# A change to a kernel

A Trainium2 kernel in raw Bass. Each change is traced through the code before it is run; then its result is given, and at the end why.

## The inputs

From the reference program:

~~~python
D_MODEL = 1024
BATCH = 1
SEQ = 512
DEPTH = 2
HEAD_DIM = 64
N_HEADS = D_MODEL // HEAD_DIM
ATTN_DIM = N_HEADS * HEAD_DIM
D_FF = 256 * ((8 * D_MODEL // 3 + 255) // 256)
ROPE_THETA = 10000.0
RMS_EPS = 1e-6
N_A_LAYERS = DEPTH // 2
N_B_LAYERS = DEPTH - N_A_LAYERS
MOBA_BLOCK = 256
MOBA_TOPK = 3
MOBA_Q_CHUNK = 16
DILATED_BRANCHES = ((128, 1), (512, 4), (2048, 16))
N_BRANCHES = len(DILATED_BRANCHES)
N_SUBLAYERS = 3
kernel_name = "yoco_moba_longnet_macaron_adaln"
_drawn_inputs = setup_inputs
def setup_inputs(seed: int = 0) -> dict:
    key = jax.random.key(seed)
    ks = jax.random.split(key, 17)
    D, F = D_MODEL, D_FF
    def w(k, shape, fan_in, gain=1.0):
        return jax.random.normal(k, shape, jnp.float32) * (gain * fan_in ** -0.5)
    def norm_gain(k, shape):
        return 1.0 + 0.05 * jax.random.normal(k, shape, jnp.float32)
    return {
        "x": jax.random.normal(ks[0], (BATCH, SEQ, D), jnp.float32),
        "c": jax.random.normal(ks[1], (BATCH, D), jnp.float32),
        "ada_w": w(ks[2], (DEPTH, D, N_SUBLAYERS * 3 * D), D, 0.5),
        "ada_b": 0.02 * jax.random.normal(ks[3], (DEPTH, N_SUBLAYERS * 3 * D), jnp.float32),
        "norm_g": norm_gain(ks[4], (DEPTH, N_SUBLAYERS, D)),
        "ffn_w_gate": w(ks[5], (DEPTH, 2, D, F), D),
        "ffn_w_up": w(ks[6], (DEPTH, 2, D, F), D),
        "ffn_w_down": w(ks[7], (DEPTH, 2, F, D), F),
        "moba_w_qkv": w(ks[8], (N_A_LAYERS, D, 3 * ATTN_DIM), D),
        "moba_w_o": w(ks[9], (N_A_LAYERS, ATTN_DIM, D), ATTN_DIM),
        "kv_ada_w": w(ks[10], (D, 2 * D), D, 0.5),
        "kv_ada_b": 0.02 * jax.random.normal(ks[11], (2 * D,), jnp.float32),
        "kv_norm_g": norm_gain(ks[12], (D,)),
        "kv_w": w(ks[13], (D, N_BRANCHES * 2 * ATTN_DIM), D),
        "dil_w_q": w(ks[14], (N_B_LAYERS, D, N_BRANCHES * ATTN_DIM), D),
        "dil_w_o": w(ks[15], (N_B_LAYERS, ATTN_DIM, D), ATTN_DIM),
        "final_g": norm_gain(ks[16], (D,)),
    }
def setup_inputs(seed=0):
    import zlib
    import numpy as np
    out = dict(_drawn_inputs(seed))
    spreads = {}
    factors = {'ada_b': 2.789, 'norm_g': 3.48, 'kv_ada_b': 8.0, 'kv_norm_g': 8.0}
    for name, (base, spread) in spreads.items():
        noise = np.random.default_rng([zlib.crc32(name.encode()), seed]).standard_normal(out[name].shape)
        drawn = base * np.exp(spread * noise) if base else spread * noise
        out[name] = __import__('jax').numpy.asarray(drawn.astype(out[name].dtype))
    for name, factor in factors.items():
        out[name] = (out[name] * factor).astype(out[name].dtype)
    return out
~~~

## The kernel

This version passes the check below. Parts that the changes do not touch are left out, as marked.

~~~python
from contextlib import ExitStack
import numpy as np
import concourse.bass as bass
from concourse import mybir
F32 = mybir.dt.float32
F32R = mybir.dt.float32r
BF16 = mybir.dt.bfloat16
ALU = mybir.AluOpType
ACT = mybir.ActivationFunctionType
P = 128
D = 1024
S = 512
# ... lines 13 to 16 left out
KT = D // P
FT = F // P
TT = S // P
G = HEADS // 4
HALF = HD // 2
NB = 3
# ... lines 23 to 30 left out
PHASES = (("ffn0", FFN_UNITS), ("mixA", 24), ("woA", 10), ("ffn1", FFN_UNITS), ("kv", 48),
          ("ffn2", FFN_UNITS), ("mixB", 24), ("woB", 10), ("ffn3", FFN_UNITS))
UNIT0, PAIR0 = {}, {}
_u = _p = 0
for _name, _n in PHASES:
    UNIT0[_name], PAIR0[_name] = _u, _p
    _u += _n
    _p += FT + 4 if _name[:3] == "ffn" else 0 if _name[:2] == "wo" else _n // 2
# ... lines 39 to 62 left out
FIRST_PRE = {"A": 8, "B": 10}
FIRST_SUBSTEPS = {"A": {0: (8,), 1: (9,)} | {step: SUBSTEPS[step] for step in range(2, 14)},
# ... lines 65 to 71 left out
X_FIRST = {"ffn0": 0, "woA": 4, "ffn1": 12, "ffn2": 16, "woB": 20, "ffn3": 28}
OUT_K = 6
OUT_N = OUT_K * P
OUT_PARTS = [(tile, (2 * j, 2 * j + 1)) for tile in range(2, KT) for j in range(OUT_K // 2)]
# ... lines 76 to 83 left out
OUT_BY_POOL = 5
OUT_IN_AHEAD = {"mixA": {10: (0,), 11: (1,), 12: (2,), 13: (3,), 14: (4,)}, "mixB": {11: (0, 1), 12: (2, 3), 13: (4,)}}
TAIL_BANK = {"woA": (0, 1, 2, 3, 4, 6, 5, 0), "woB": (0, 1, 2, 4, 5, 6, 7, 0)}
# ... lines 87 to 93 left out
ROT_LATE = (0, None, 1)
def build(nc, x_t, c_col, ada_first, ada, ada_bias, gains, gate_up, down, mixa_w, kv_w, mixb_w, cos_t, sin_t,
          mask_a, mask_b, ident_in, out):
    with ExitStack() as ctx:
        def sem(name):
            return ctx.enter_context(nc.semaphore(name))
        def sb(stack, name, shape, dt=F32):
            return stack.enter_context(nc.sbuf_tensor(name, shape, dt))
        x = sb(ctx, "x", [P, KT, S])
        h_hi = sb(ctx, "h_hi", [P, KT, S], F32R)
# ... lines 104 to 160 left out
        ps = ctx.enter_context(nc.psum_tensor("ps", [P, 8, 512], F32))
        flat = ps[:].rearrange("p b n -> p (b n)")
        rb = ps[:, 4, :]
        stat = ps[:, 5, 0:TT]
        shift_ps = ps[:, 5, 8:12]
        first_ps = [ps[:, (6, 7, 5)[k % 3], 0:2] for k in range(KT)]
# ... lines 167 to 169 left out
        O_BANK = {"A": 5, "B": 3}
        OT_BANK = {"A": 7, "B": 3}
# ... lines 172 to 174 left out
        dram_q = {"A": scratch("qa", (G, 1, 2, 2, P, S)), "B": scratch("qb", (G, NB, 2, 2, P, S))}
        dram_k = {"A": scratch("ka", (G, 1, 2, 2, P, S)), "B": scratch("kb", (G, NB, 2, 2, P, S))}
        dram_v = {"A": scratch("va", (G, 1, 4, P, TT * 2 * HD)), "B": scratch("vb", (G, NB, 4, P, TT * 2 * HD))}
# ... lines 178 to 202 left out
        xar_done, h_hi_done, h_lo_done = sem("xar_done"), sem("h_hi_done"), sem("h_lo_done")
        rope_done = sem("rope_done")
        q_stored, k_stored, v_stored = sem("q_stored"), sem("k_stored"), sem("v_stored")
        q_direct = sem("q_direct")
        q_landed, k_landed, v_landed = sem("q_landed"), sem("k_landed"), sem("v_landed")
# ... lines 208 to 210 left out
        s_done, negmax_done, exp_done = sem("s_done"), sem("negmax_done"), sem("exp_done")
# ... lines 212 to 214 left out
        ot_done = sem("ot_done")
        att_done = sem("att_done")
        out_in_low = sem("out_in_low")
        h_read = sem("h_read")
# ... lines 219 to 224 left out
        def classes(ap):
            return ap.rearrange("p (c l) -> p c l", c=4)
        def by_class(ap):
            return ap.rearrange("p (l c) -> p c l", c=4)
        def h_count(name):
            order = ("ffn0", "mixA", "woA", "ffn1", "kv", "ffn2", "mixB", "woB", "ffn3")
            return KT * order.index(name)
# ... lines 232 to 238 left out
        def w_dma(sp, u, slot, src, first=False):
# ... lines 240 to 243 left out
        def w_split_hi(act, u, slot, n=UNIT, first=False):
# ... lines 245 to 247 left out
            nc.scalar.copy(w_hi[:, slot, 0:n], w_raw[:, slot, 0:n]).then_inc(w_hi_done, 1)
# ... lines 249 to 256 left out
        def pe_k_tile(bank, slot, k4, in_hi, in_lo, k, last_k):
            for j in range(2):
                cols = slice(k4 * PAIR + j * P, k4 * PAIR + (j + 1) * P)
                mm = three_passes(ps[:, bank + j, :], w_hi[:, slot, cols], w_lo[:, slot, cols],
                                  in_hi[:, k, :], in_lo[:, k, :], k == 0, k == last_k)
            return mm
        def pe_k_tile_v(bank, slot, k4, k, last_k, in_hi=h_hi, in_lo=h_lo):
            cols = slice(k4 * PAIR, (k4 + 1) * PAIR)
            for t in range(TT):
                o = ps[:, bank + t // 2, (t % 2) * PAIR:(t % 2 + 1) * PAIR]
# ... lines 267 to 271 left out
        def pe_keep_busy(n, bank=0):
            for _ in range(n):
                nc.tensor.matmul(ps[:, bank, :], idle[:, 0:P], idle[:], start=True, stop=True)
# ... lines 275 to 300 left out
        def pe_first_pairs(pe):
            for k in range(KT):
# ... lines 303 to 308 left out
                for pair in range(2):
                    for half in range(2):
                        c = (2 * pair + k % 2) * PAIR + half * P
                        mm = three_passes(ps[:, 2 * pair + half, :], w_hi[:, j % 2, c:c + P],
                                          w_lo[:, j % 2, c:c + P], h_hi[:, k, :], h_lo[:, k, :],
# ... lines 314 to 338 left out
        def pe_late_pair(pe, name):
# ... lines 340 to 344 left out
            def rows(ks, halves=(0, 1)):
                for k in ks:
                    pe.wait_ge(late_lo_done, KT * e + k + 1)
                    for j in halves:
                        mm = three_passes(ps[:, j, :], weights(w_hi, k, j), weights(w_lo, k, j),
                                          h_hi[:, k, :], h_lo[:, k, :], k == 0, k == KT - 1)
# ... lines 351 to 401 left out
        def pe_pair(pe, u0, pair, bank, ks, in_hi, in_lo, k_ready=None, between=None):
# ... lines 403 to 415 left out
        def pe_ffn(pe, f):
            name = f"ffn{f}"
            u0, p0, h0 = UNIT0[name], PAIR0[name], h_count(name)
# ... lines 419 to 421 left out
            def body(i, block=None):
                for b in range(2):
                    between = (lambda: pe_ada_sum(pe, block)) if block is not None and b == 0 else None
                    pair = p0 + b - 2 if f == 2 and isinstance(i, int) and i == 0 else i * 2 + p0 + b
                    pe_pair(pe, i * 4 + u0 + 2 * b, pair, 2 * b, FULL_KS, h_hi, h_lo,
# ... lines 427 to 430 left out
            elif f == 0:
# ... lines 432 to 457 left out
        def pe_out_part(pe, name, part):
            tile, ks = part
            if ks[0] == 0:
                out_unit_ready(pe, name, tile)
                if tile < 3:
                    pe.wait_ge(pair_free, PAIR0[name] + (1 if tile < (2 if name == "woA" else 1) else 2))
                else:
                    pe.wait_ge(part_added, (0 if name == "woA" else KT) + tile - 2)
            for k in ks:
                if tile == 0 and k < OUT_BY_POOL:
                    pe.wait_ge(out_in_low, (0 if name == "woA" else OUT_BY_POOL) + k + 1)
                elif tile == 0:
                    pe.wait_ge(h_lo_done, h_count(name) + k + 1)
                cols = slice(k * P, (k + 1) * P)
                mm = three_passes(ps[:, tile % 3, :], w_hi[:, tile % 2, cols], w_lo[:, tile % 2, cols],
                                  h_hi[:, k, :], h_lo[:, k, :], k == 0, k == OUT_K - 1)
            if ks[-1] == OUT_K - 1:
                mm.then_inc(unit_used, 1)
        def pe_out_tail(pe, name, tile, k):
            slot, c = tile // 4, (tile % 4 * 2 + k - OUT_K) * P
            if k == OUT_K:
                if tile % 4 == 0:
                    out_unit_ready(pe, name, 8 + slot)
                if tile == 0:
                    pe.wait_ge(h_lo_done, h_count(name) + OUT_K + 1)
                scored = G * STEPS * (1 if name == "woA" else 2)
                if tile < 3:
                    pe.wait_ge(part_added, (0 if name == "woA" else KT) + (7, 8, 6)[tile])
                elif tile == KT - 1:
                    pe.wait_ge(x_first, X_FIRST[name] + 1)
                elif TAIL_BANK[name][tile] in (6, 7):
                    pe.wait_ge(pt_lo_done, scored)
                elif name == "woB" or tile == 4:
                    pe.wait_ge(negmax_done, scored)
                elif tile == 6:
                    pe.wait_ge(o_done, scored)
            elif tile == 0:
                pe.wait_ge(h_lo_done, h_count(name) + KT)
            mm = three_passes(ps[:, TAIL_BANK[name][tile], :], w_hi[:, slot, c:c + P], w_lo[:, slot, c:c + P],
                              h_hi[:, k, :], h_lo[:, k, :], k == OUT_K, k == KT - 1)
            if k == KT - 1:
                mm.then_inc(unit_used if tile % 4 == 3 else tile_done, 1)
        def pe_kv(pe):
            u0, p0, h0 = UNIT0["kv"], PAIR0["kv"], h_count("kv")
            def h_ready(pe, k):
                pe.wait_ge(h_lo_done, h0 + k + 1)
            def values(i):
                for j in range(4):
# ... lines 506 to 510 left out
                    for k in (2 * j, 2 * j + 1):
                        cols = slice(k % 2 * 2 * PAIR, (k % 2 + 1) * 2 * PAIR)
                        for t in range(TT):
                            tokens = slice(t * P, (t + 1) * P)
                            mm = three_passes(ps[:, V_BANK + t, :], kv_h_hi[:, k, tokens], kv_h_lo[:, k, tokens],
# ... lines 516 to 526 left out
        def pe_mixer(pe, name):
            layer = name[-1]
            is_a = layer == "A"
            nb = 1 if is_a else NB
            u0, p0, h0 = UNIT0[name], PAIR0[name], h_count(name)
# ... lines 532 to 534 left out
            def substep(g, n):
                pair, k = n // KT, n % KT
                unit = n // 4
                first = isinstance(g, int) and g == 0
                second = isinstance(g, int) and g == 1 and n < KT
# ... lines 540 to 542 left out
                if is_a:
# ... lines 544 to 550 left out
                    else:
                        mm = pe_k_tile(bank, unit % 2, k % 4, h_hi, h_lo, k, KT - 1)
                else:
# ... lines 554 to 559 left out
                    for j in range(2):
# ... lines 561 to 564 left out
                        mm = three_passes(ps[:, FIRST_BANKS[unit] if first else unit % 3, :], w_hi[:, unit % 2, cols],
                                          w_lo[:, unit % 2, cols], h_hi[:, kt, :], h_lo[:, kt, :],
# ... lines 567 to 569 left out
                elif n > 20 - 1 and not is_a and isinstance(g, int) and g == G - 1:
                    mm.then_inc(h_read, 1)
            def score(a, s):
                sl, i = (s // 4) % 2, s % 4
                if i == 0:
                    pe.wait_ge(k_landed, a * 512 + 128 * (hd0 + s // 4) + 128)
# ... lines 576 to 603 left out
            def weigh_v(a, s):
                sl, o_ps = (s // 4) % 2, ps[:, O_BANK[layer], 0:2 * HD]
# ... lines 606 to 620 left out
            def transpose_o(a, hp):
                pe.wait_ge(o_done, a * STEPS + st0 + (9 if hp == 0 else 16))
                pe.wait_ge(att_done, a * 2 + 2 * (st0 // STEPS) + hp + 1)
                for t in range(TT):
                    mm = nc.tensor.transpose(ps[:, OT_BANK[layer], t * P:(t + 1) * P],
                                             o_rows[:, t, hp * P:(hp + 1) * P], ident[:])
                mm.then_inc(ot_done, 1)
            def group(g, a, following):
# ... lines 629 to 637 left out
                wo = "wo" + layer
                def early(n):
                    if following is not None:
                        substep(following, n)
                    else:
                        pe_out_part(pe, wo, OUT_AHEAD[n])
# ... lines 644 to 649 left out
                for s in range(STEPS):
# ... lines 651 to 654 left out
                    if s == 15:
                        early(0)
# ... lines 657 to 664 left out
                early(1)
                transpose_p(a, 15)
                weigh_v(a, 14)
                early(2)
                weigh_v(a, 15)
                early(3)
                transpose_o(a, 1)
                if following is None:
                    early(4)
# ... lines 674 to 676 left out
            wo, a = "wo" + layer, G - 1
            for s in range(STEPS):
# ... lines 679 to 682 left out
                for part in subs[:1]:
                    pe_out_part(pe, wo, part)
                if s == 15:
                    pe_out_tail(pe, wo, 0, OUT_K)
                if s >= 1:
                    transpose_p(a, s - 1)
                for part in subs[1:]:
                    pe_out_part(pe, wo, part)
                if s == 15:
                    pe_out_tail(pe, wo, 2, OUT_K)
                if s >= 2:
                    weigh_v(a, s - 2)
            pe_out_tail(pe, wo, 3, OUT_K)
            transpose_p(a, 15)
            weigh_v(a, 14)
            pe_out_tail(pe, wo, 1, OUT_K)
            weigh_v(a, 15)
            pe_out_tail(pe, wo, 4, OUT_K)
            transpose_o(a, 1)
            for tile in (5, 6):
                pe_out_tail(pe, wo, tile, OUT_K)
            for tile in range(KT - 1):
                pe_out_tail(pe, wo, tile, KT - 1)
            for k in (OUT_K, KT - 1):
                pe_out_tail(pe, wo, KT - 1, k)
        def ada_dma(sp, block, k, first=False):
# ... lines 709 to 758 left out
        def mod_store(dve, block):
# ... lines 760 to 763 left out
            at = slice(block, block + 1) if isinstance(block, int) else bass.ds(block, 1)
# ... lines 765 to 793 left out
        def late_high(act, name, n, col_n):
            act.wait_ge(col_ready, col_n)
            nc.scalar.activation(h_hi[:, n, :], x[:, n, :], ACT.Copy, scale=a_col[:, n:n + 1]).then_inc(late_hi_done, 1)
        def late_low(dve, name, n):
            dve.wait_ge(late_hi_done, KT * LATE.index(name) + n + 1)
            nc.vector.scalar_tensor_tensor(out=h_lo[:, n, :], in0=x[:, n, :], scalar=a_col[:, n:n + 1],
                                           in1=h_hi[:, n, :].bitcast(F32), op0=ALU.mult,
# ... lines 801 to 805 left out
        def late_scale(dve, name):
# ... lines 807 to 812 left out
            view = by_class if name == "mixA" else classes
            for j in range(2):
                nc.vector.tensor_tensor(view(scaled[:, j, :]), classes(ps[:, j, :]), classes(factor),
# ... lines 816 to 829 left out
        def dve_norm(dve, name, r, block, gain_row, col_n):
            h0, view = h_count(name), by_class if name == "mixA" else classes
            to_hi, to_lo = (kv_h_hi, kv_h_lo) if name == "kv" else (h_hi, h_lo)
# ... lines 833 to 840 left out
            def low(k):
                dve.wait_ge(h_hi_done, h0 + k + 1)
                nc.vector.scalar_tensor_tensor(out=view(to_lo[:, k, :]), in0=classes(tmp[:, 3 + k % 2, :]),
# ... lines 844 to 860 left out
        def dve_first(dve):
# ... lines 862 to 868 left out
            def low(k):
                dve.wait_ge(h_hi_done, k + 1)
                nc.vector.scalar_tensor_tensor(out=h_lo[:, k, :], in0=tmp[:, 3 + k % 2, :],
                                               scalar=mod[:, 0, k:k + 1], in1=h_hi[:, k, :].bitcast(F32),
# ... lines 873 to 904 left out
            for b in range(2):
                dve.wait_ge(silu_done, b + 1)
                nc.vector.tensor_tensor(prod[:, b, :], ps[:, 2 * b + 1, :], silu_g[:, b, :],
# ... lines 908 to 915 left out
        def act_first(act):
# ... lines 917 to 925 left out
            for k in range(KT):
                act.wait_ge(xar_done, k + 1)
                nc.scalar.activation(h_hi[:, k, :], tmp[:, 3 + k % 2, :], ACT.Identity,
                                     bias=mod[:, 0, k:k + 1]).then_inc(h_hi_done, 1)
# ... lines 930 to 933 left out
            nc.scalar.activation(silu_g[:, 0, :], ps[:, 0, :], ACT.Silu).then_inc(silu_done, 1)
            act.wait_ge(unit_used, 4)
            nc.scalar.activation(silu_g[:, 1, :], ps[:, 2, :], ACT.Silu).then_inc(silu_done, 1)
            w_split_hi(act, 5, 1)
            for b in range(2):
                act.wait_ge(pair_free, b + 3)
                nc.scalar.copy(act_hi[:, b:b + 1, :], prod[:, b:b + 1, :]).then_inc(act_hi_done, 1)
# ... lines 941 to 949 left out
        def next_rows(dve, block, rows):
            h0 = h_count("ffn2")
            def low(k):
                dve.wait_ge(h_hi_done, h0 + k + 1)
                nc.vector.scalar_tensor_tensor(out=h_lo[:, k, :], in0=next_tmp[:, k % 2, :],
                                               scalar=mod[:, block, k:k + 1], in1=h_hi[:, k, :].bitcast(F32),
# ... lines 956 to 965 left out
        def next_high(act, block, rows):
            x0 = KT * NORMS.index("ffn2")
            for k in rows:
                act.wait_ge(xar_done, x0 + k + 1)
                nc.scalar.activation(h_hi[:, k, :], next_tmp[:, k % 2, :], ACT.Identity,
                                     bias=mod[:, block, k:k + 1]).then_inc(h_hi_done, 1)
        def act_norm(act, name, block):
            x0, view = KT * NORMS.index(name), by_class if name == "mixA" else classes
            to_hi = kv_h_hi if name == "kv" else h_hi
            for k in range(KT):
# ... lines 976 to 978 left out
                nc.scalar.activation(view(to_hi[:, k, :]), classes(tmp[:, 3 + k % 2, :]), ACT.Identity,
                                     bias=mod[:, block, k:k + 1]).then_inc(h_hi_done, 1)
# ... lines 981 to 983 left out
            if name in LATE:
                act.wait_ge(xar_done, x0 + KT)
                nc.scalar.copy(late_views(name)[0], rb).then_inc(rb_kept_done, 1)
# ... lines 987 to 1020 left out
        def dve_residual(dve, name, u0, p0, ks, r, res, block, factor, col_n, ada_block=None, late=None):
# ... lines 1022 to 1028 left out
            def body(i, last):
                for b in range(2):
# ... lines 1031 to 1038 left out
                    for j in range(2):
                        n = i * 4 + 2 * b + j
                        nc.vector.scalar_tensor_tensor(
                            out=x[:, bass.ds(n, 1), :], in0=ps[:, 2 * b + j:2 * b + j + 1, :],
# ... lines 1043 to 1057 left out
        def act_ffn(act, f, r_next, late=None):
            name = f"ffn{f}"
            u0, p0 = UNIT0[name], PAIR0[name]
            def body(i, last=False):
                for b in range(2):
# ... lines 1063 to 1065 left out
                    nc.scalar.activation(silu_g[:, b, :], ps[:, 2 * b, :], ACT.Silu).then_inc(silu_done, 1)
# ... lines 1067 to 1069 left out
                    t = slice(t, t + 1) if isinstance(t, int) else bass.ds(t, 1)
                    nc.scalar.copy(act_hi[:, t, :], prod[:, b:b + 1, :]).then_inc(act_hi_done, 1)
# ... lines 1072 to 1079 left out
        def dve_ffn(dve, f, r_next, block, col_n, late=None):
# ... lines 1081 to 1083 left out
            def space_free():
                dve.wait_ge(k_stored, 16 * (4 if f == 1 else 16))
                dve.wait_ge(v_stored, 16 * (4 if f == 1 else 16))
                dve.wait_ge(q_stored, 16 * (16 if f == 3 else 4))
            if f == 3:
                space_free()
            def body(i, q0=None, block=None, summed=None):
                for b in range(2):
                    u, p, t = i * 4 + u0 + 2 * b, i * 2 + p0 + b, i * 2 + b
                    w_split_lo(dve, u + 2, 0)
                    if f in (1, 2) and isinstance(i, int) and 2 * i + b == 2 * f - 2:
# ... lines 1095 to 1101 left out
                    nc.vector.tensor_tensor(prod[:, b, :], ps[:, 2 * b + 1, :], silu_g[:, b, :],
# ... lines 1103 to 1105 left out
                    at = slice(t, t + 1) if isinstance(t, int) else bass.ds(t, 1)
# ... lines 1107 to 1115 left out
            elif f == 0:
# ... lines 1117 to 1131 left out
        def sp_ffn(sp, f):
# ... lines 1133 to 1148 left out
            elif f == 0:
# ... lines 1150 to 1189 left out
        def rope_multiply(dve, x1, x2, rope_n, halves=(0, 1), early=False):
# ... lines 1191 to 1193 left out
            for half in halves:
                for n in (2 * half, 2 * half + 1):
                    src, table = factors[n]
                    op = nc.vector.tensor_tensor(tmp[:, n, :], ps[:, src, :], table[:], ALU.mult)
                if half == 0 and early:
# ... lines 1199 to 1201 left out
        def rope_add(pool, pair, n, late=None, half_n=None):
            if late is not None:
                pool.wait_ge(late_rope, 2 * LATE.index(late) + 1)
            elif half_n is not None:
# ... lines 1206 to 1213 left out
            elif half_n is not None:
# ... lines 1215 to 1217 left out
        def rot_high(act, n, busy, busy_n, late=None):
            if busy is None:
                for half in range(2):
                    act.wait_ge(rope_done, n * 2 + half + 1)
                    op = nc.scalar.copy(rot_buffer(late)[:, 0, half, :], rotated[:, half, :])
# ... lines 1223 to 1226 left out
            nc.scalar.copy(rot_buffer(late)[:, 0], rotated[:]).then_inc(rot_hi_done, 1)
# ... lines 1228 to 1232 left out
        def rot_store(pool, n, dst, dst_sem, late=None):
            st = rot_buffer(late)
            pool.wait_ge(rot_lo_done, n + 1)
            pool.sem_inc(carrier, 1)
            pool.dma_start(dst.rearrange("a h p t -> p a h t"), st.bitcast(F32)).then_inc(dst_sem, 16)
        def v_part(half, part):
            return v_out[:, :, 2 * half:2 * half + 2, part, :].rearrange("p j t d -> p t j d")
        def v_ps(bank, half):
            return ps[:, bank + half, :].rearrange("p (t j d) -> p t j d", t=2, j=4)
        def v_high(act, bank, n, used):
            act.wait_ge(unit_used, used)
            act.wait_ge(v_stored, n * 16)
            for half in range(2):
                nc.scalar.copy(v_part(half, 0), v_ps(bank, half)).then_inc(v_hi_done, 1)
# ... lines 1247 to 1253 left out
        def v_store(pool, pair, dst):
            pool.wait_ge(pair_free, pair + 3)
            pool.sem_inc(carrier, 1)
            pool.dma_start(dst.rearrange("j p n -> p j n"),
# ... lines 1258 to 1262 left out
        def v_both_ps(q, half):
            return ps[:, V_BANK + 2 * half:V_BANK + 2 * half + 2, q * PAIR:(q + 1) * PAIR].rearrange(
                "p t (j d) -> p t j d", j=4)
        def act_kv(act, block):
            u0, n0 = UNIT0["kv"], rope_before("kv") // 2
            def body(i, first=False):
                if first:
                    w_split_hi(act, i * 8 + u0 + 5, 1)
                    rot_high(act, n0, k_stored, 64)
                for j in range(6 if first else 2, 10):
                    w_split_hi(act, i * 8 + u0 + j, j % 2)
                    if j in (4, 6):
                        n = j // 2 - 2
                        rot_high(act, i * 2 + n + n0, k_stored, i * 32 + 16 * n + 64)
                act.wait_ge(unit_used, i * 8 + u0 + 8)
                act.wait_ge(v_stored, i * 32 + 64)
                for half in range(2):
                    for q in range(2):
                        nc.scalar.copy(v_both_part(q, half, 0), v_both_ps(q, half)).then_inc(v_hi_done, 1)
# ... lines 1282 to 1324 left out
        def pool_kv(pool):
            p0 = PAIR0["kv"]
            def body(i, first=False):
                for q in range(2):
                    n = i * 2 + q + rope_before("kv") // 2
                    rope_add(pool, i * 4 + p0 + q, n, "kv" if first and q == 0 else None)
                    rot_store(pool, n, dram_k["B"].rearrange("g b a h p t -> (g b) a h p t")
                              .rearrange("(n q) a h p t -> n q a h p t", q=2)[i, q], k_stored)
# ... lines 1333 to 1364 left out
        def load_rows(sp, tile, dram, a, j, copy, part, landed, n_b=None):
            n_b = dram.shape[1] if n_b is None else n_b
            for half in range(2):
                row = 64 * copy + 32 * half
# ... lines 1369 to 1371 left out
        def head_free(sp, layer, a, j, done):
            if layer == "A" and isinstance(a, int) and a == 0 and j == 0:
                return
            if layer == "B" and isinstance(a, int) and a == 0 and j == 1:
                sp.wait_ge(done, 4 * HEADS)
                return
            sp.wait_ge(done, (a * 4 + (0 if layer == "A" else HEADS) + j - 1) * 4 + 1)
        def load_k(sp, layer, a, j):
            if j == 0:
                sp.wait_ge(k_stored, (a + 1) * 16 if layer == "A" else 16 * 16)
            head_free(sp, layer, a, j, s_done)
            for copy in range(2):
                load_rows(sp, k_hi, dram_k[layer], a, j, copy, 0, k_landed)
                load_rows(sp, k_lo, dram_k[layer], a, j, copy, 1, k_landed)
        def load_v(sp, layer, a, j):
            if j == 0:
                sp.wait_ge(v_stored, (a + 1) * 16 if layer == "A" else 16 * 16)
            head_free(sp, layer, a, j, pv_done)
            nb = 1 if layer == "A" else NB
            sp.dma_start(v_st[:, j % 2, 0:nb].rearrange("p b t a d -> p b (t a d)").bitcast(F32),
                         dram_v[layer][a, :, j].rearrange("b p n -> p b n")).then_inc(v_landed, 16)
        def q_rows(sp, src, n, b, landed):
            sp.wait_ge(rot_lo_done, n + 1)
            for part in range(2):
                for half in range(2):
                    row = 64 * part + 32 * half
                    sp.dma_start(q_st[row:row + 32, 0, b, :].bitcast(F32),
                                 src[0:32, part, half, :].bitcast(F32)).then_inc(landed, 16)
        def load_q(sp, layer, a, j):
            first = isinstance(a, int) and a == 0 and j == 0
            if layer == "A" and first:
                q_rows(sp, rot_st, rope_before("mixA") // 2 + 1, 0, q_landed)
                return
            if layer == "B" and j == 0:
                direct = (1, 2) if first else (2,)
                sp.wait_ge(q_stored, a * 48 + 64 + 48 - 16 * len(direct))
                head_free(sp, layer, a, j, s_done)
                for part in range(2):
                    load_rows(sp, q_st, dram_q[layer], a, j, part, part, q_landed, 3 - len(direct))
                for b in direct:
                    q_rows(sp, rot_buffer(ROT_LATE[b] if first else None),
                           a * 3 + rope_before("mixB") // 2 + b, b, q_direct)
                return
            if j == 0:
# ... lines 1416 to 1421 stand in the diff
        def mixer_bases(name):
            is_a = name[-1] == "A"
            return is_a, 1 if is_a else NB, 0 if is_a else HEADS, 0 if is_a else STEPS * G
        def sp_mixer(sp, name, weights):
            layer, u0 = name[-1], UNIT0[name]
            for j in range(3):
                w_dma(sp, u0 + j, j % 2, weights[j])
            load_tables(sp, name)
            w_dma(sp, u0 + 3, 1, weights[3])
            def group(g, a, gemm, attend):
                def unit(j):
                    if gemm:
                        w_dma(sp, g * 6 + u0 + j, j % 2, weights[g * 6 + j])
                early = not attend and layer == "B"
                loaded = layer == "B" and isinstance(a, int) and a == 0
                if early:
                    load_k(sp, layer, g, 0)
# ... lines 1439 to 1452 stand in the diff
                        load_v(sp, layer, a, j + 1)
                    unit(6 + j)
                if gemm and layer == "A":
                    load_q(sp, layer, g, 0)
                    load_k(sp, layer, g, 0)
                    unit(9)
                    load_v(sp, layer, g, 0)
                elif gemm:
                    if not early:
                        load_k(sp, layer, g, 0)
                        load_v(sp, layer, g, 0)
                    unit(9)
                    load_q(sp, layer, g, 0)
            group(0, None, True, False)
            group(1, 0, True, True)
            with sp.Fori(2, G) as g:
                group(g, g - 1, True, True)
            a = G - 1
            for j, after_q, after_v in ((0, (), (28, 29)), (1, (30,), (31,)), (2, (32,), (33,))):
                load_k(sp, layer, a, j + 1)
                load_q(sp, layer, a, j + 1)
                for n in after_q:
                    w_dma(sp, u0 + n, n % 2, weights[n])
                load_v(sp, layer, a, j + 1)
                for n in after_v:
                    w_dma(sp, u0 + n, n % 2, weights[n])
        def act_mixer(act, name):
            is_a, nb, hd0, st0 = mixer_bases(name)
            u0 = UNIT0[name]
            rope0 = rope_before(name) // 2
            def rot(g, pair):
                first = isinstance(g, int) and g == 0
                if first and pair < 2 or first and not is_a:
                    rot_high(act, rope0 + pair, None, 0, ROT_LATE[pair])
                    return
                if is_a and isinstance(g, int) and g == 1 and pair == 0:
                    act.wait_ge(q_landed, 64)
                    rot_high(act, g * 2, q_stored, 16)
                    return
                if is_a:
                    n, busy, busy_n = g * 2 + pair, (k_stored, q_stored)[pair], g * 16 + 16 * pair
                else:
                    n, busy, busy_n = g * 3 + rope0 + pair, q_stored, g * 48 + 64 + 16 * pair
                    if pair == 0 and not (isinstance(g, int) and g == 0):
# ... lines 1497 to 1504 left out
            def round_pt(a, s):
                w = (s % 4 + 1 if is_a else 6) * P
                act.wait_ge(t_done, a * STEPS + st0 + s + 1)
                nc.scalar.copy(pt_hi[:, s % 2, 0:w], pt_ps[:, 0:w]).then_inc(pt_hi_done, 1)
            def att_copy(a, hp):
                act.wait_ge(ot_done, a * 2 + 2 * (st0 // STEPS) + hp + 1)
                bank, n = OT_BANK[name[-1]], a * 2 + hp
                n = slice(n, n + 1) if isinstance(n, int) else bass.ds(n, 1)
                nc.scalar.copy(att[:, n, :], ps[:, bank:bank + 1, :]).then_inc(att_done, 1)
            def group(g, a, gemm, attend, early):
                def split(j):
                    if gemm:
                        out = isinstance(g, int) and g * 6 + j >= 6 * G
                        w_split_hi(act, g * 6 + u0 + j, j % 2, OUT_N if out else UNIT)
                if not attend:
                    split(5)
                    rot(g, 0)
                    split(6)
                    rot(g, 1)
                    split(7)
                    if is_a:
                        v_high(act, mixa_bank(g, 2), g, g * 6 + u0 + 6)
                        split(8)
                    else:
                        split(8)
                        rot(g, 2)
                    return
                for s in range(STEPS):
                    if s == (12 if is_a else 11):
                        att_copy(a, 0)
                    if s >= 1:
                        round_pt(a, s - 1)
                    exp(a, s)
                    if s in SPLIT_HI:
                        split(SPLIT_HI[s])
                    if gemm and s in ROT_HI[name]:
                        rot(g, ROT_HI[name][s])
                    if gemm and is_a and s == 14:
                        v_high(act, mixa_bank(g, 2), g, g * 6 + u0 + 6)
                    if not early:
                        for k in OUT_IN_AHEAD[name].get(s, ()):
                            act_out_in(act, "wo" + name[-1], k)
# ... lines 1547 to 1555 stand in the diff
            wo, a = "wo" + name[-1], G - 1
            for s in range(STEPS):
                if s == (12 if is_a else 11):
                    att_copy(a, 0)
                if s >= 1:
                    round_pt(a, s - 1)
                exp(a, s)
                for k in OUT_IN.get(s, ()):
                    act_out_in(act, wo, k)
# ... lines 1565 to 1571 stand in the diff
            if name == "woA" and k in (0, 4):
                act.wait_ge(unit_used, UNIT0[name] - (1 if k == 0 else 0))
            elif k < OUT_BY_POOL and k % 2 == 0 and name == "woB":
                act.wait_ge(h_read, k // 2 + 1)
            if k >= OUT_K - 2:
                act.wait_ge(att_done, (0 if name == "woA" else KT) + k + 2)
# ... lines 1578 to 1588 stand in the diff
            act.wait_ge(stat_done, r)
            act.wait_ge(rope_done, 16 if name == "woA" else 64)
            for n in range(KT):
                act.wait_ge(x_first, X_FIRST[name] + n + 1)
                if n >= 3:
                    act.wait_ge(sum_done, n - 2 + 9 * (r - 1))
                nc.scalar.activation(tmp[:, n % 2 if n else 2, :], x[:, n, :], ACT.Square).then_inc(sq_done, 1)
                if n == 3:
                    w_split_hi(act, u0 + 10, 0)
            w_split_hi(act, u0 + 11, 1)
        def pool_out_in(pool, name, k):
            pool.wait_ge(h_hi_done, h_count(name) + k + 1)
            nc.gpsimd.tensor_tensor(classes(h_lo[:, k, :]), out_view(name)(att[:, k, :]),
                                    classes(h_hi[:, k, :].bitcast(F32)),
                                    ALU.subtract).then_inc(out_in_low, 1)
        def dve_out_in(dve, name, k, src=None):
            dve.wait_ge(h_hi_done, h_count(name) + k + 1)
            src = att[:, k, :] if src is None else src
            nc.vector.tensor_tensor(classes(h_lo[:, k, :]), out_view(name)(src),
                                    classes(h_hi[:, k, :].bitcast(F32)),
                                    ALU.subtract).then_inc(h_lo_done, k + 1 if k == OUT_BY_POOL else 1)
        def dve_out_low(dve, name, n):
            w_split_lo(dve, UNIT0[name] + n, n % 2, OUT_N if n < 8 else UNIT)
        def dve_out_add(dve, name, n):
            dve.wait_ge(unit_used, UNIT0[name] + n + 1)
            nc.vector.scalar_tensor_tensor(out=x[:, n, :], in0=ps[:, n % 3, :], scalar=g_col[:, n:n + 1],
                                           in1=x[:, n, :], op0=ALU.mult, op1=ALU.add).then_inc(part_added, 1)
        def dve_out_tail(dve, name, r):
            u0 = UNIT0[name]
            dve_out_in(dve, name, KT - 1, ps[:, OT_BANK[name[-1]], :])
            def add_square(n):
                dve.wait_ge(sq_done, n + 8 * r + 1)
# ... lines 1621 to 1623 left out
            for n in range(KT):
                if n % 4 == 3:
                    dve.wait_ge(unit_used, u0 + 9 + n // 4)
                else:
                    dve.wait_ge(tile_done, (0 if name == "woA" else 6) + n - n // 4 + 1)
                if n == 0:
                    dve.wait_ge(part_added, KT if name == "woA" else 2 * KT)
                nc.vector.scalar_tensor_tensor(out=x[:, n, :], in0=ps[:, TAIL_BANK[name][n], :],
# ... lines 1632 to 1638 left out
        def dve_mixer(dve, name, g_block, col_n, stored):
# ... lines 1640 to 1652 left out
            def o_scale(a, s):
# ... lines 1654 to 1658 left out
                parts = ps[:, O_BANK[name[-1]], 0:2 * HD].rearrange("p (h d) -> p d h", h=2)
                o_sum = ps[:, O_BANK[name[-1]], (2 + s % 2) * HD:(3 + s % 2) * HD]
# ... lines 1661 to 1671 left out
            def read_out(g, pair, half):
# ... lines 1673 to 1675 left out
                elif is_a:
                    bank = mixa_bank(g, pair)
                    rope_multiply(dve, bank, bank + 1, g * 4 + rope0 + 2 * pair, (half,),
                                  isinstance(g, int) and g == 0)
                else:
                    banks = 2 * pair % 3, (2 * pair + 1) % 3
                    if isinstance(g, int) and g == 0:
                        banks = FIRST_BANKS[2 * pair:2 * pair + 2]
                    rope_multiply(dve, *banks, g * 6 + rope0 + 2 * pair, (half,), isinstance(g, int) and g == 0)
            def rot_n(g, pair):
                return g * (2 if is_a else 3) + rope0 // 2 + pair
            def group(g, a, gemm, attend, early):
                def split(j):
                    if gemm:
                        out = isinstance(g, int) and g * 6 + j >= 6 * G
                        w_split_lo(dve, g * 6 + u0 + j, j % 2, OUT_N if out else UNIT)
                if not attend:
                    for pair in range(3):
                        if pair == 0:
# ... lines 1695 to 1700 left out
                            mod_store(dve, stored)
                            split(5)
                            rot_low(dve, rot_n(g, 0), ROT_LATE[0])
# ... lines 1704 to 1713 left out
                            split(8)
                        if pair == 1 or not is_a:
                            rot_low(dve, rot_n(g, pair), ROT_LATE[pair])
                    return
                first = isinstance(g, int) and g == 1
                if first:
                    read_out(g, 0, 0)
                    read_out(g, 0, 1)
                for s in range(STEPS):
                    negated_max(a, s)
                    if s in SPLIT_LO:
                        split(SPLIT_LO[s])
                    halves = READ_OUT[name].get(s, ()) if gemm and not (first and s <= 2) else ()
                    for pair, half in halves[:1]:
                        read_out(g, pair, half)
                    if s >= 1:
                        split_pt(a, s - 1)
                    for pair, half in halves[1:]:
                        read_out(g, pair, half)
                    if s >= 2:
                        o_scale(a, s - 2)
                    if gemm and s in ROT_LO[name]:
                        rot_low(dve, rot_n(g, ROT_LO[name][s]))
                split_pt(a, 15)
                o_scale(a, 14)
                o_scale(a, 15)
                if early:
                    split(8)
            group(0, None, True, False, True)
            groups(dve, is_a, lambda g: group(g, g - 1, True, True, True))
            group(G - 1, G - 2, True, True, False)
            wo, a = "wo" + name[-1], G - 1
# ... lines 1746 to 1754 stand in the diff
                    split_pt(a, s - 1)
                for k in OUT_IN.get(s, ()):
                    dve_out_in(dve, wo, k)
                if s >= 2:
                    o_scale(a, s - 2)
                if s in OUT_ADD:
                    dve_out_add(dve, wo, OUT_ADD[s])
            dve_out_add(dve, wo, 7)
            split_pt(a, 15)
            o_scale(a, 14)
            o_scale(a, 15)
        def pool_mixer(pool, name):
            layer = name[-1]
            is_a, nb, hd0, st0 = mixer_bases(name)
            p0, rope0 = PAIR0[name], rope_before(name)
            def group(g, last=False):
                for pair in range(3):
                    p = g * 3 + p0 + pair
                    if is_a and pair == 2:
# ... lines 1774 to 1779 stand in the diff
                        out_low()
                    first = isinstance(g, int) and g == 0
                    rope_add(pool, p, n, name if pair == 0 and first else None,
                             (1 if is_a else 1 + pair) if pair > 0 and first else None)
                    if not is_a:
                        if pair == 2:
                            pool.wait_ge(q_direct, g * 64 + 128)
                        if pair == 1 and first:
                            pool.wait_ge(q_stored, 64 + 16)
# ... lines 1789 to 1796 stand in the diff
                        rot_store(pool, n, dram_k["A"][g, 0], k_stored)
            def out_low():
                for k in range(OUT_BY_POOL):
                    pool_out_in(pool, "wo" + layer, k)
            group(0)
            with pool.Fori(1, G - 1) as g:
                group(g)
            group(G - 1, True)
            w_split_lo(pool, UNIT0["wo" + layer] + 9, 1)
        block = ctx.enter_context(nc.Block())
        @block.sync
        def _(sp):
            sp.dma_start(c_in[:], c_col).then_inc(c_landed, 16)
            for n in range(X_PARTS):
                part = slice(n * KT // X_PARTS, (n + 1) * KT // X_PARTS)
                sp.dma_start(x[:, part, :], x_t[:, part, :]).then_inc(x_in[n], 16)
            first_w_dma(sp, 0)
            sp.dma_start(mod_bias[:], ada_bias).then_inc(consts_in, 16)
            sp.dma_start(gain[:], gains).then_inc(consts_in, 16)
            sp.dma_start(ident[:], ident_in).then_inc(consts_in, 16)
            for n, v in enumerate(FIRST_ORDER):
                first_dma(sp, v)
                if n in (3, 8, 12):
                    first_w_dma(sp, {3: 1, 8: 2, 12: 3}[n])
            sp_ffn(sp, 0)
            sp_mixer(sp, "mixA", mixa_w)
            sp_ffn(sp, 1)
            sp_kv(sp)
            sp_ffn(sp, 2)
            sp_mixer(sp, "mixB", mixb_w)
            sp_ffn(sp, 3)
            for k in range(KT):
# ... lines 1829 to 1832 left out
        def _(act):
# ... lines 1834 to 1843 left out
            act_out_tail(act, "woA", 2)
# ... lines 1845 to 1858 left out
            act_out_tail(act, "woB", 5)
# ... lines 1860 to 1864 left out
        def _(dve):
# ... lines 1866 to 1878 left out
            dve_out_tail(dve, "woA", 2)
# ... lines 1880 to 1893 left out
            dve_out_tail(dve, "woB", 5)
# ... lines 1895 to 1978 left out
    order = class_order()
# ... lines 1980 to 2036 left out
~~~

## The check

Each version is built for the chip and then run in the instruction-level simulator with its race detector on. The run must end, and the outputs must be finite and agree with the reference within bounds. A version can fail by a data race, a semaphore race, a deadlock, NaN or inf, wrong values, a read of memory that it has not written, or a refusal by the build. The simulator fills memory that was never written with NaN and refuses most reads of bytes that still belong to an earlier tile.

## Change 1, to the kernel above

~~~diff
--- before.py
+++ after.py
@@ -1416,6 +1416,8 @@
                 sp.wait_ge(q_stored, (a + 1) * 16)
             elif j == 1 and layer == "B":
                 sp.wait_ge(q_stored, a * 48 + 64 + 48)
+            elif j == 1 and isinstance(a, int) and a == 0:
+                sp.wait_ge(q_stored, 16)
             head_free(sp, layer, a, j, s_done)
             for part in range(2):
                 load_rows(sp, q_st, dram_q[layer], a, j, part, part, q_landed)
@@ -1439,14 +1441,13 @@
                     load_v(sp, layer, g, 0)
                 unit(4)
                 for j in range(3):
-                    if early and j == 1:
-                        load_k(sp, layer, g, 1)
-                    if early and j == 2:
-                        load_v(sp, layer, g, 1)
                     if attend and not (loaded and j == 0):
                         load_k(sp, layer, a, j + 1)
                     if j == 0:
                         unit(5)
+                    if early and j == 0:
+                        load_k(sp, layer, g, 1)
+                        load_v(sp, layer, g, 1)
                     if attend:
                         load_q(sp, layer, a, j + 1)
                     if attend and not (loaded and j == 0):
@@ -1547,9 +1548,9 @@
                 round_pt(a, 15)
                 if early:
                     split(8)
-                att_copy(a, 1)
-                if not early:
-                    act_out_in(act, "wo" + name[-1], OUT_BY_POOL)
+                    att_copy(a, 1)
+                else:
+                    act_out_bank(act, "wo" + name[-1], OUT_BY_POOL)
             group(0, None, True, False, True)
             groups(act, is_a, lambda g: group(g, g - 1, True, True, True))
             group(G - 1, G - 2, True, True, False)
@@ -1565,7 +1566,7 @@
                 if s in OUT_HIGH:
                     act_out_high(act, wo, OUT_HIGH[s])
             round_pt(a, 15)
-            act_out_last(act, wo)
+            act_out_bank(act, wo, KT - 1)
         def out_view(name):
             return by_class if name == "woA" else classes
         def act_out_in(act, name, k):
@@ -1578,11 +1579,13 @@
             nc.scalar.copy(classes(h_hi[:, k, :]), out_view(name)(att[:, k, :])).then_inc(h_hi_done, 1)
         def act_out_high(act, name, n):
             w_split_hi(act, UNIT0[name] + n, n % 2, OUT_N if n < 8 else UNIT)
-        def act_out_last(act, name):
-            act.wait_ge(ot_done, KT if name == "woA" else 2 * KT)
-            nc.scalar.copy(classes(h_hi[:, KT - 1, :]),
+        def act_out_bank(act, name, k):
+            if name == "woB" and k < OUT_K and k % 2 == 0:
+                act.wait_ge(h_read, k // 2 + 1)
+            act.wait_ge(ot_done, k + (1 if name == "woA" else KT + 1))
+            nc.scalar.copy(classes(h_hi[:, k, :]),
                            out_view(name)(ps[:, OT_BANK[name[-1]], :])).then_inc(h_hi_done, 1)
-            act.wait_ge(h_hi_done, h_count(name) + KT)
+            act.wait_ge(h_hi_done, h_count(name) + k + 1)
             act.sem_inc(att_done, 1)
         def act_out_tail(act, name, r):
             u0 = UNIT0[name]
@@ -1746,9 +1749,10 @@
             dve.wait_ge(mod_ready, g_block + 1)
             nc.vector.tensor_scalar(g_col[:], mod[:, g_block, :], 1.0, None, ALU.mult).then_inc(col_ready, 1)
             dve.wait_ge(col_ready, col_n)
-            dve_out_in(dve, wo, OUT_BY_POOL)
             for s in range(STEPS):
                 negated_max(a, s)
+                if s == 0:
+                    dve_out_in(dve, wo, OUT_BY_POOL, ps[:, OT_BANK[name[-1]], :])
                 if s in OUT_LOW:
                     dve_out_low(dve, wo, OUT_LOW[s])
                 if s >= 1:
@@ -1774,6 +1778,9 @@
                         if last:
                             out_low()
                         v_store(pool, p, dram_v["A"][g, 0])
+                        if isinstance(g, int) and g == 0:
+                            pool.wait_ge(k_landed, 128)
+                            rot_store(pool, n, dram_q["A"][g, 0], q_stored)
                         continue
                     n = g * (2 if is_a else 3) + rope0 // 2 + pair
                     if last and pair == 2:
@@ -1789,8 +1796,8 @@
                         rot_store(pool, n, dram_q["B"][g, pair], q_stored,
                                   ROT_LATE[pair] if isinstance(g, int) and g == 0 else None)
                     elif isinstance(g, int) and g == 0:
-                        dst, stored = ((dram_k, k_stored), (dram_q, q_stored))[pair]
-                        rot_store(pool, n, dst["A"][g, 0], stored, ROT_LATE[pair])
+                        if pair == 0:
+                            rot_store(pool, n, dram_k["A"][g, 0], k_stored, ROT_LATE[pair])
                     elif pair == 0:
                         rot_store(pool, n, dram_q["A"][g, 0], q_stored)
                     else:
~~~

### Trace

1. Hunks in order.
- `load_q`: new SP wait `q_stored` ≥ 16 for layer A, a = 0, j = 1.
- `sp_mixer.group`: for layer B's first group, `load_k(g, 1)` and `load_v(g, 1)` move to just after `unit(5)`. Touches k_hi, k_lo, v_st, k_landed, v_landed.
- `act_mixer.group`: `att_copy(a, 1)` runs only when `early`; the last attending group calls `act_out_bank(…, 5)` instead.
- `act_out_last` becomes `act_out_bank(name, k)`, called with 5 and 7: bank 7 (A) or 3 (B), h_hi row k, h_hi_done, att_done.
- DVE: `dve_out_in(5)` moves behind `negated_max(a, 0)` and reads the OT bank.
- Pool: group 0's layer A q store moves from pair 1 to pair 2, behind `v_store` and `k_landed` ≥ 128.

2. Names in the moved store. The branch `if is_a and pair == 2` uses `n` before this trip assigns it. Pair 1 of the same call set `n = g * 2 + rope0 // 2 + pair`, so the value is pair 1's number, the q number. The buffer argument was `ROT_LATE[1]`, which is None; the new call omits it and gets the default None. The same source and number go to `dram_q["A"][0, 0]`.

3. Can Pool hang on `k_landed` ≥ 128? `load_k(A, 0, 0)` issues 2 copies × 2 tensors × 2 halves = 8 DMAs of 16, giving 128. It waits for `k_stored` ≥ 16, which Pool's pair 0 store supplies earlier. SP reaches it after units 4 to 8 and `load_q(0, 0)`, whose `rot_lo_done` wait is met by DVE's pair 1 low split. None of these printed waits asks for `q_stored`. There is no cycle.

4. Could later k loads meet that wait with other increments? `load_k(0, 1)` passes `head_free` only with `s_done` ≥ 1, and the first score has itself waited for `k_landed` ≥ 128. The first 128 therefore precede any more. The Trainium skill's DMA page warns about two in-flight DMAs sharing a semaphore; here the full count of the first set is reached before the next set is issued.

5. Who overwrites rot_st before the delayed q store has read it? Group 1 pair 0 on ACT does `act.wait_ge(q_landed, 64)` and `rot_high(act, g * 2, q_stored, 16)`. Both readers, the direct rows and the store, are covered. Pair 1 waits for q_stored ≥ 32. On Pool, group 1's `rope_add` still follows the store's `rot_lo_done` wait, so the rotated buffer keeps its guard.

6. Read of dram_q. Heads 1 to 3 of a = 0 read it. SP reaches j = 1 first, with the new `sp.wait_ge(q_stored, 16)`; j = 2 and 3 follow in SP order. Group 1's increment of q_stored depends on ACT having seen 16, so only the first store can meet the wait. In the Fori, `a` is not an int, so the branch is absent and j = 0 carries its own wait.

7. Layer B's early loads. For j = 1, `head_free` waits for 64, all of layer A's steps, met long before. The store waits, 16 × 16, are met in j = 0's calls just ahead. Could slot 1 still hold bytes of another use? The declarations are left out, so an alias cannot be checked; unit 5's place in the weight sequence is the only printed gate. The k_landed thresholds are cumulative and the order k(0), k(1) is unchanged. As before, no printed wait separates these two sets ahead of PE's wait; the move changes when they start.

8. att_done by hand, G = 4. `transpose_o(0, 0)` wants 1 before any copy, so one increment comes first. Copies 0 to 4 bring 6. The replaced copy 5 was the seventh; `act_out_bank(5)` supplies it through `sem_inc`. `transpose_o(3, 0)` wants 7 (15 in B), and `act_out_in(6)` wants 8. Totals hold. The sequencer increment alone would prove nothing about the engine, but `act.wait_ge(h_hi_done, h_count(name) + k + 1)` comes first: rows 0 to 4 are issued by s = 14 (A) or 13 (B), row 5 makes the count 6.

9. ot_done: a = 2, hp = 1 is transpose six; the wait is k + 1 = 6 in A and 8 + 6 = 14 in B. For k = 7 it is 8 and 16, the old values. The h_read clause fires for neither 5 nor 7; row 5 had none in `act_out_in` either, and ACT has passed row 4's wait for 3 (woB) or for unit_used (woA).

10. Operands: ACT reads PSUM and writes SBUF. The DVE subtraction takes one PSUM and one SBUF input, which the Trainium skill's PSUM page allows. att row 5 loses its writer; its printed readers, ACT's copy and DVE's default source, are both replaced, and Pool takes rows 0 to 4.

11. The OT bank now has a later DVE reader that att_done does not cover. In A, bank 7's next printed writer is `transpose_o(3, 0)`, which needs `o_done` of 48 + 9; those increments come from DVE instructions queued after the read. ACT's own read precedes DVE's through h_hi_done.

12. In B, bank 3 is also the O bank, so `weigh_v(3, 0)` at s = 2 writes it. Does it wait for the DVE read? Its waits are left out. DVE runs `dve_out_in` at s = 0 and `split_pt(a, 0)` at s = 1, so a wait for the low half of PT orders it. A second order exists if tile 0's k = 5 has run on PE by then, since it waits for `h_lo_done` + 6.

13. Could that k = 5 wait close a cycle? DVE now needs score(3, 0) before row 5's low half. If `OUT_AHEAD[4]`, run before the last loop, held tile 0 with k = 5, PE would stall before scoring. Its contents are left out. `early(4)` is one tile's part, while both tiles 0 and 1 need row 5 after `transpose_o(2, 1)`, so at least one of those parts must be in the last loop. This does not place tile 0's. The question remains open, without a printed line that makes the cycle.

14. Forecast: every printed count, buffer and order closes. The riskiest new access is DVE's read of the OT bank in the last group, closed in A by `o_done` and in B by DVE order ahead of `split_pt`, if PE waits for it. A deadlock through the unseen `OUT_AHEAD[4]` is the main alternative, and a race on bank 3 or an aliased slot the next. A pass is expected.

Verdict before the run: it passes the check (chance of passing: 69 in 100).

### Result

The version passed the check. It also gave the right result on a Trainium2 chip.

## Why change 1 passed

A near version failed with a data race:

~~~text
RaceCondition: Single-core race (core 0)
READ(qa) without proper synchronization with prior op WRITE(qa) that updates q_stored to 16, but this READ only waited on q_stored >= 0. Both are SDMA packets (numbered per (queue, engine) ring, over the whole run, in the order their producers registered them): prior is packets on SWDGE queue 0 (qPoolDynamic) engines 0,1,2,3,4,5,6,7,8,9,10,11,12,13,14,15 (#2 on engine 0); current is packets on HWDGE queue of SP (qSPDynamicHW) engines 0,1,2,3,4,5,6,7,8,9,10,11,12,13,14,15 (#176 on engine 0): different DMA queues, and nothing but a waited semaphore orders packets across queues. Remedy: wait the  [cut]
[cut]
~~~

From that version to this one:

~~~diff
--- before.py
+++ after.py
@@ -1417,4 +1417,6 @@
             elif j == 1 and layer == "B":
                 sp.wait_ge(q_stored, a * 48 + 64 + 48)
+            elif j == 1 and isinstance(a, int) and a == 0:
+                sp.wait_ge(q_stored, 16)
             head_free(sp, layer, a, j, s_done)
             for part in range(2):
@@ -1440,12 +1442,11 @@
                 unit(4)
                 for j in range(3):
-                    if early and j == 1:
-                        load_k(sp, layer, g, 1)
-                    if early and j == 2:
-                        load_v(sp, layer, g, 1)
                     if attend and not (loaded and j == 0):
                         load_k(sp, layer, a, j + 1)
                     if j == 0:
                         unit(5)
+                    if early and j == 0:
+                        load_k(sp, layer, g, 1)
+                        load_v(sp, layer, g, 1)
                     if attend:
                         load_q(sp, layer, a, j + 1)
~~~

The riskiest edit is on Pool: group 0's layer A q store moves behind `v_store(pool, p, dram_v["A"][g, 0])` and `pool.wait_ge(k_landed, 128)`. SP's `load_q` for a = 0, j = 1 reads that scratch. Its `head_free` asks only for `s_done` ≥ 1, which says nothing about the store.

The line that keeps it right is `sp.wait_ge(q_stored, 16)`. Heads 2 and 3 follow in SP order, and ACT's own q_stored wait of 16 holds back group 1's increment.

The near version lacks that line. Its message names READ(qa) on SP's queue against the WRITE(qa) on qPoolDynamic that updates q_stored to 16, with the reader having waited only on q_stored ≥ 0. The deciding rule is in the message: nothing but a waited semaphore orders packets across queues. The DMA page agrees.

Before the change, j = 1 had no such wait either. The protection was likely `load_v(0, 0)`: its `v_stored` wait of 16 covered a V store issued after the q store on the same Pool queue, and the DMA page says each engine's semaphore write lands after that engine's earlier writes. Moving the q store behind the V store removed this cover. The second hunk, which moves layer B's early loads, does not bear on this race.

The trace in hindsight. The forecast was right. Step 6 decided it by pairing the moved store with the new wait, though without naming the old cover through v_stored.

Recounted: 2 × 2 × 2 × 16 = 128; copies 0 to 4 plus one give 6; attention waits 7 and 15; transpose waits 6 and 14; o_done 48 + 9 = 57.

Step 11 rests on left-out lines for DVE raising o_done, step 12 for PE's waits, step 7 for declarations, step 13 for OUT_AHEAD. The run settles step 13's deadlock and reports no race on bank 3 or a slot. Step 7's k_landed sets have no printed wait between them, but the run reports no semaphore race on them either.

To carry over. When a DRAM store moves behind another store on its queue, list the later loads that relied on the other store's semaphore, and check that each now comes after a wait that covers the moved store, as the wait on its own semaphore does here.
